# A change to a kernel

A Trainium2 kernel in raw Bass. Each change is traced through the code before it is run; then its result is given, and at the end why.

## The inputs

From the reference program:

~~~python
D_MODEL = 1024
BATCH = 1
SEQ = 256
DEPTH = 2
CHUNK = 64
PLE_DIM = 256
EPS = 1e-6
N_EVEN = (DEPTH + 1) // 2
N_ODD = DEPTH // 2
MIX_WIDTH = D_MODEL
A_HEADS = 8
A_HEAD_DIM = MIX_WIDTH // 2 // A_HEADS
A_WIDTH = A_HEADS * A_HEAD_DIM
GMLP_BLOCK = 128
B_WIDTH = MIX_WIDTH - A_WIDTH
CONV_W = 3
AB_IN = 2 * A_WIDTH + 3 * B_WIDTH
C_HEAD_DIM = 128
C_HEADS = D_MODEL // C_HEAD_DIM
C_WIDTH = C_HEADS * C_HEAD_DIM
D_FF = ((8 * D_MODEL // 3 + 127) // 128) * 128
N_EXPERTS = 8
TOP_K = 2
E_FF = 7 * D_MODEL // 2
kernel_name = "hybrid_gmlp_shortconv_hgrn2_moe_trunk"
_drawn_inputs = setup_inputs
def setup_inputs(seed: int = 0) -> dict:
    key = jax.random.key(seed)
    ks = iter(jax.random.split(key, 32))
    f32 = jnp.float32
    def nrm(shape, scale):
        return jax.random.normal(next(ks), shape, f32) * scale
    return {
        "x": nrm((BATCH, SEQ, D_MODEL), 1.0),
        "p": nrm((DEPTH, BATCH, SEQ, PLE_DIM), 1.0),
        "norm_g": 1.0 + nrm((DEPTH, 4, D_MODEL), 0.1),
        "w_in_ab": nrm((N_EVEN, D_MODEL, AB_IN), D_MODEL ** -0.5),
        "a_ln_g": 1.0 + nrm((N_EVEN, A_WIDTH), 0.1),
        "a_ln_b": nrm((N_EVEN, A_WIDTH), 0.1),
        "a_ws": nrm((N_EVEN, A_HEADS, GMLP_BLOCK, GMLP_BLOCK), GMLP_BLOCK ** -0.5),
        "a_bs": 1.0 + nrm((N_EVEN, A_HEADS, GMLP_BLOCK), 0.1),
        "b_conv": nrm((N_EVEN, CONV_W, B_WIDTH), CONV_W ** -0.5),
        "w_out_ab": nrm((N_EVEN, MIX_WIDTH, D_MODEL), MIX_WIDTH ** -0.5),
        "ffn_w_gu": nrm((N_EVEN, D_MODEL, 2 * D_FF), D_MODEL ** -0.5),
        "ffn_w_down": nrm((N_EVEN, D_FF, D_MODEL), D_FF ** -0.5),
        "w_in_c": nrm((N_ODD, D_MODEL, 4 * C_WIDTH), D_MODEL ** -0.5),
        "lb_param": nrm((DEPTH, C_WIDTH), 0.5),
        "c_onorm_g": 1.0 + nrm((N_ODD, C_WIDTH), 0.1),
        "w_out_c": nrm((N_ODD, C_WIDTH, D_MODEL), C_WIDTH ** -0.5),
        "w_router": nrm((N_ODD, D_MODEL, N_EXPERTS), D_MODEL ** -0.5),
        "b_router": nrm((N_ODD, N_EXPERTS), 0.01),
        "e_w_gu": nrm((N_ODD, N_EXPERTS, D_MODEL, 2 * E_FF), D_MODEL ** -0.5),
        "e_w_down": nrm((N_ODD, N_EXPERTS, E_FF, D_MODEL), E_FF ** -0.5),
        "ple_w_proj": nrm((DEPTH, PLE_DIM, D_MODEL), PLE_DIM ** -0.5),
        "ple_w_gate": nrm((DEPTH, D_MODEL, D_MODEL), D_MODEL ** -0.5),
    }
def setup_inputs(seed=0):
    import zlib
    import numpy as np
    out = dict(_drawn_inputs(seed))
    spreads = {}
    factors = {}
    for name, (base, spread) in spreads.items():
        noise = np.random.default_rng([zlib.crc32(name.encode()), seed]).standard_normal(out[name].shape)
        drawn = base * np.exp(spread * noise) if base else spread * noise
        out[name] = __import__('jax').numpy.asarray(drawn.astype(out[name].dtype))
    for name, factor in factors.items():
        out[name] = (out[name] * factor).astype(out[name].dtype)
    return out
~~~

## The kernel

This version passes the check below. Parts that the changes do not touch are left out, as marked.

~~~python
from contextlib import ExitStack
import concourse.bass as bass
from concourse import mybir
ALU = mybir.AluOpType
ACT = mybir.ActivationFunctionType
AXX = mybir.AxisListType.X
F32 = mybir.dt.float32
F32R = mybir.dt.float32r
BF16 = mybir.dt.bfloat16
I32 = mybir.dt.int32
U8 = mybir.dt.uint8
P = 128
# ... lines 13 to 16 left out
N = 512
EPS = 1e-6
V_N00, V_N02, V_N10, V_N12, V_LB0, V_LB1, V_ABS, V_CONV, V_ON, V_COLS = 0, 8, 16, 24, 32, 40, 48, 56, 68, 76
def trunk(nc, x_d, pT_d, columns_d, norm_g, w_in_ab, a_ln_g, a_ln_b, wsT_d, w_out_ab, ffn_w_gu,
          ffn_w_down, w_in_c, c_onorm_g, w_out_c, w_router, b_router, e_w_gu, e_w_down,
          ple_w_proj, ple_w_gate, out_d):
    _, SEQ, D = x_d.shape
    T = SEQ // P
    KT = D // P
    HK = KT // 2
    FF = ffn_w_down.shape[1]
    FB = FF // 256
    E = e_w_down.shape[1]
    EF = e_w_down.shape[2]
    EU = EF // N
    ITEM = 6 * EU
    CAP = 96
    MAIN = 4 * CAP
    XTRA = T * P * 2 // (CAP + 1)
    assert 3 * CAP >= T * P
# ... lines 37 to 43 left out
    G_PLE0 = G_FFN + 3 * FB
# ... lines 45 to 48 left out
    with ExitStack() as ctx:
# ... lines 50 to 66 left out
        he_last = nc.alloc_sbuf_tensor_at("he_last", [P, MAIN], F32, offset=hT_at)
        he = sb("he", [P, MAIN])
# ... lines 69 to 72 left out
        before = sb("before", [P, P], BF16)
# ... lines 74 to 90 left out
        PS = ctx.enter_context(nc.psum_tensor("PS", [P, 8, N], F32))
# ... lines 92 to 107 left out
        PAIRS = (FB - 3) // 2 - 1
# ... lines 109 to 114 left out
        selT = junk[:, :].bitcast(F32).rearrange("p (t n) -> p t n", t=T)[:, :, MAIN:N]
# ... lines 116 to 132 left out
        acc = area(0, 2).rearrange("p (t n) -> p t n", t=T)
# ... lines 134 to 149 left out
        xe = gain[:, 0:KT * CAP].rearrange("p (k c) -> p k c", c=CAP)
        xg_turned = xn[:, 0, 0:KT * CAP].rearrange("p (k c) -> p k c", c=CAP)
        ye = raw[:, 0, 0:D]
# ... lines 153 to 178 left out
        silu_done, h_ready, cur_step = sem("silu_done"), sem("h_ready"), sem("cur_step")
# ... lines 180 to 194 left out
        ye_rest = sem("ye_rest")
        go_act, go_dve = sem("go_act"), sem("go_dve")
        ye_act, sc_done, acc_done = sem("ye_act"), sem("scattered"), sem("acc_done")
# ... lines 198 to 240 left out
        def _(sp):
# ... lines 242 to 268 left out
            with sp.Fori(0, (FB - 1) // 2) as it:
# ... lines 270 to 272 left out
            load_down(G_PLE0 - 1, FB - 1)
# ... lines 274 to 303 left out
            def load_item(i, e, following):
                with sp.Fori(0, EU - 1) as u:
                    unit_gu(G_MOE + 4, e, u + 1, i * EU + u)
                    unit_down(G_MOE + 8, e, u, i * EU + u)
                if following is not None:
                    unit_gu(G_MOE + ITEM - 2, following, 0, i * EU)
                    unit_down(G_MOE + ITEM + 2, e, EU - 1, i * EU)
                else:
                    unit_down(G_MOE + ITEM - 2, e, EU - 1, i * EU)
# ... lines 313 to 336 left out
        def _(pool):
# ... lines 338 to 396 left out
            pool.memset(xg_rows[0:CAP, :], 0.0).then_inc(rows_clear, 1)
# ... lines 398 to 400 left out
            def write_rows(i):
# ... lines 402 to 404 left out
                pool.indirect_dma_start(ybuf[0:ROWS, :], bass.IndirectOffsetOnAxis(ap=dst[0:CAP, :], axis=0), yo[0:CAP, :],
                                        None, bounds_check=ROWS - 1, oob_is_err=False).then_inc(rows_written, 16)
            def fetch_rows(i, first=False):
# ... lines 408 to 413 left out
                pool.indirect_dma_start(xg_rows[0:CAP, :], None, xbuf[:, :],
                                        bass.IndirectOffsetOnAxis(ap=origin[0:CAP, :], axis=0),
# ... lines 416 to 427 left out
            pool.dma_start(acc, ybuf[0:SEQ, :].rearrange("(t p) n -> p t n", p=P)).then_inc(y_loaded, 16)
            pool.dma_start(xn[:, :, :], ybuf[SEQ:ROWS, :].rearrange("(t p) n -> p t n", p=P)).then_inc(y_loaded, 16)
            pool.wait_ge(used, last_item * (EU * 2 * RING) + (2 * (G_MOE + ITEM - 4)))
# ... lines 431 to 435 left out
        def _(pe):
# ... lines 437 to 442 left out
            def part(g, s, t, pair, h, first, last):
                for j in (2 * s, 2 * s + 1):
                    r = slice(j * N, (j + 1) * N)
                    tok = slice(t * P, (t + 1) * P)
                    m = split_matmul(PS[:, banks_of[pair][t], :], xT_hi[:, HK * h + j, tok], xT_lo[:, HK * h + j, tok],
                                     w_hi[:, g % RING, r], w_lo[:, g % RING, r],
                                     first and j == 0, last and j == HK - 1)
                return m
            def half_granule(g, pair, h, first, last, turns=0):
                for s in range(2):
                    pe.wait_ge(lo_done, turns * 2 * RING + (2 * g + s + 1))
                    for t in range(T):
                        m = part(g, s, t, pair, h, first, last)
                    m.then_inc(used, 1)
            def seg(g, pair, h, t, first, last, ready=None, closing=False, turns=0):
                if ready is not None:
                    pe.wait_ge(xT_ready, 2 * (ready + t) + h + 1)
                for s in range(2):
                    if t == 0:
                        pe.wait_ge(lo_done, turns * 2 * RING + (2 * g + s + 1))
                    m = part(g, s, t, pair, h, first, last)
# ... lines 464 to 468 left out
            def tile_by_tile(granules, ready, turn=(), closing=False, turns=0):
                for t in range(T):
                    for g, pair, h, first, last in granules:
                        if g == granules[-1][0] and t < len(turn):
                            turn[t]()
                        seg(g, pair, h, t, first, last, ready, closing and last, turns)
# ... lines 475 to 548 left out
            def ffn_turn(n, b):
                pe.wait_ge(h_ready, n)
# ... lines 551 to 607 left out
            pe.wait_ge(hT_ready, FB - 1)
            down_half(G_FFN + 13, 0, PAIRS)
            ffn_turn(FB, 4)
            down_half(G_FFN + 13, 1, PAIRS)
            ffn_last(G_PLE0 - 1, FB)
# ... lines 613 to 781 left out
            def gather(quarter):
                for k in (2 * quarter, 2 * quarter + 1):
                    for t in range(T):
                        m = pe.matmul(PS[:, GATHERED[quarter], (k % 2) * P:(k % 2) * P + CAP], xn[:, t, k * P:(k + 1) * P],
                                      sel[:, t, 0:CAP], start=(t == 0), stop=(t == T - 1), skip_group_check=True)
                m.then_inc(gat_done, 1)
            def turn_sel():
                for t in range(T):
                    m = pe.matmul(PS[0:CAP, 3, t * P:(t + 1) * P], sel16[:, t, 0:CAP], ident16[:, :], start=True, stop=True,
                                  skip_group_check=True)
                m.then_inc(tsel_psum, 1)
            def turn_rows():
                for t in range(T):
                    for a in range(2):
                        for c in range(0, CAP, 32):
# ... lines 797 to 799 left out
            def strips(bank, tokens, w, start, stop):
                for k in range(CAP // 32):
                    pe.matmul(PS[CAP:P, bank, k * P:(k + 1) * P], tokens[k], w[:, MAIN:N], start=start and k == 0, stop=stop,
                              skip_group_check=True)
                    m = pe.matmul(PS[32 * k:32 * (k + 1), bank, 0:MAIN], tokens[k], w[:, 0:MAIN], start=start, stop=stop,
# ... lines 805 to 808 left out
            def unit_gu(g, turns, sides=(0, 1), quarters=False):
                for side in sides:
                    for k in range(KT):
# ... lines 812 to 817 left out
                        m = strips(side, [xe[:, k, c:c + 32] for c in range(0, CAP, 32)],
# ... lines 819 to 821 left out
            def turned_tokens(b, block=he):
                if b < 3:
                    return [block[:, b * P + a:b * P + a + 32] for a in range(0, CAP, 32)]
                return [block[:, k * P + CAP:(k + 1) * P] for k in range(3)]
            def down_round(g, j, r, c, start, stop, block=he):
                return strips(4 + c, turned_tokens(2 * j + r, block), raw_part(g + j, r)[:, c * N:(c + 1) * N], start, stop)
            def wide_round(g, j, r, start):
# ... lines 829 to 835 left out
                def rest(k):
                    c = k % 2 * (N // 2)
                    return pe.matmul(PS[CAP:P, 4 + k // 2, c:c + N // 2], tokens[k], w[:, N + N // 2:2 * N],
# ... lines 839 to 844 left out
                bank5(2)
                rest(2)
                bank5(0)
                return bank4(2)
            def unit_down(g, n, turns, first=False):
                pe.wait_ge(hT_ready, n)
                for j in range(2):
                    for r in range(2):
                        landed(g + j, r, turns)
                        m = wide_round(g, j, r, first and j == 0 and r == 0)
                        m.then_inc(used, 1)
            def unit_down_last(g, n, turns, first=False):
                pe.wait_ge(hT_ready, n)
                for j in range(2):
                    for r in range(2):
                        landed(g + j, r, turns)
                        for c in range(2):
                            m = down_round(g, j, r, c, first and j == 0 and r == 0, True)
                        m.then_inc(used, 1)
            def last_down(g, n, turns):
                pe.wait_ge(hT_ready, n)
                for j, r, c in ((0, 0, 0), (0, 0, 1), (0, 1, 0), (0, 1, 1), (1, 0, 0), (1, 1, 0), (1, 0, 1), (1, 1, 1)):
                    if c == 0:
                        landed(g + j, r, turns)
                    m = down_round(g, j, r, c, False, j == 1 and r == 1, he_last)
                    if c == 1:
                        m.then_inc(used, 1)
                    elif j == 1 and r == 1:
                        m.then_inc(y_half, 1)
            def item(i, last, first=False):
                if first:
                    pe.wait_ge(silu_done, FB + 1)
                    unit_gu(G_MOE + 4, 0, (0,))
                else:
                    pe.wait_ge(h_ready, i * EU + (FB + 1))
                    unit_gu(G_MOE + 4, i * EU, (0,))
                if last:
                    turn_sel()
                else:
                    pe.wait_ge(sel_ready, i + 3)
                    turn_rows()
                if first:
                    pe.wait_ge(h_ready, FB + 1)
                unit_gu(G_MOE + 4, i * EU, (1,))
                pe.wait_ge(y_evac, i + 1)
                down = unit_down_last if last else unit_down
                down(G_MOE + 8, i * EU + (FB + 1), i * EU, True)
                with pe.Fori(1, EU - 1 if last else EU) as u:
                    pe.wait_ge(go_act, i * EU + u)
                    pe.wait_ge(go_dve, i * EU + u)
                    pe.wait_ge(h_ready, i * EU + u + (FB + 1))
                    unit_gu(G_MOE + 4, i * EU + u)
                    down(G_MOE + 8, i * EU + u + (FB + 1), i * EU + u)
                if last:
                    pe.wait_ge(pT_ready, 2)
                    proj_half(1, G_MOE, 0, 0, (0, 2))
                    pe.wait_ge(selT_ready, 1)
                    last_down(G_MOE + ITEM - 2, i * EU + (FB + EU), i * EU)
            warm(3)
            pe.wait_ge(xn_ready, T)
            pe.wait_ge(sel_ready, 1)
            for quarter in range(4):
                gather(quarter)
            unit_gu(G_MOE, 0, (0,), True)
            pe.wait_ge(sel_ready, 2)
            turn_rows()
            unit_gu(G_MOE, 0, (1,))
            item(0, False, True)
            pe.wait_ge(table_ready, 1)
            last_item = pe.value_load(itab[0:1, 0:1], min_val=E - 1, max_val=ITEMS - 1)
            with pe.Fori(1, last_item) as i:
                item(i, False)
            item(last_item, True)
            def scatter(t, c):
                pe.matmul(PS[:, (4, 1)[t] + c, :], selT[0:CAP, t, :], ye[0:CAP, c * N:(c + 1) * N], start=True, stop=True,
                          skip_group_check=True).then_inc(sc_done, 1)
            for c in range(2):
                pe.wait_ge(ye_act, c + 1)
                pe.wait_ge(ye_rest, c + 1)
                scatter(0, c)
            proj_half(1, G_MOE, 1, 0, (0, 2))
            for c in range(2):
                scatter(1, c)
            turn_x(4, 0, True)
            hold(6, 0)
            for t in range(T):
                for j in range(4):
                    if t == 0 and j == 2:
                        turn_x(4, 1, True)
                    seg(G_MOE + 1 + j, OUT_FINAL + j // 2, j % 2, t, j % 2 == 0, j % 2 == 1, 5 * T, j % 2 == 1)
        @block.scalar
        def _(act):
            def hi(g, turns=0):
                for s in range(2):
                    part = slice(s * HW, (s + 1) * HW)
                    if g >= RING:
                        act.wait_ge(used, turns * 2 * RING + (2 * (g - RING) + s + 1))
                    act.wait_ge(raw_full[raw_slot(g)][s], raw_count(g, turns))
                    act.activation(w_hi[:, g % RING, part], raw_part(g, s), ACT.Copy).then_inc(hi_done, 1)
            def product(g, turns=0):
                act.wait_ge(used, turns * 2 * RING + 2 * g)
            def his(a, b):
                for g in range(a, b):
                    hi(g)
            def xT_half(t, n, v, b, final=False):
                act.wait_ge(xT_psum, 2 * T * n + 2 * t + b + 1)
                if v is None:
                    act.activation(xT_hi[:, HK * b:HK * (b + 1), t * P:(t + 1) * P],
                                   PS[:, tile_bank(t, final) + b, :].rearrange("p (k c) -> p k c", k=HK),
                                   ACT.Copy).then_inc(xT_act, 1)
                    return
                for j in range(HK):
                    kt, src = HK * b + j, PS[:, tile_bank(t, final) + b, j * P:(j + 1) * P]
                    m = act.activation(xT_hi[:, kt, t * P:(t + 1) * P], src, ACT.Copy,
# ... lines 959 to 982 left out
            act.activation(sg[:, 0:1], ones[:, 0:1], ACT.Copy)
# ... lines 984 to 991 left out
            for k in range(KT):
                m = act.activation(wr[:, k, :], wr[:, k, :], ACT.Copy, scale=vcol[:, V_N12 + k:V_N12 + k + 1])
# ... lines 994 to 1001 left out
            by_tile(xb, PS[:, 2:4, :], ACT.Copy, 0, xb_ready)
            his(9, 12)
            product(G_AB + 8)
            by_tile(bg, PS[:, 6:8, :], ACT.Copy, 0, bg_ready)
            act.wait_ge(cT_psum, 1)
            act.activation(cT[:, :, 2:SEQ + 2], PS[:, 2:4, :].rearrange("p b (k s) -> p (b k) s", k=2),
                           ACT.Copy).then_inc(cT_ready, 1)
# ... lines 1009 to 1011 left out
            act.activation(xT_hi[:, HK:KT, :], ybT, ACT.Copy).then_inc(yb_act, 1)
# ... lines 1013 to 1016 left out
            act.activation(xT_hi[:, 0:HK, :], PS[:, 0:2, :].rearrange("p b (k s) -> p (b k) s", k=2),
                           ACT.Copy).then_inc(ya_act, 1)
# ... lines 1019 to 1036 left out
            def hT(n, b):
                act.wait_ge(hT_psum, n)
                act.activation(hT_hi[:, :], PS[:, b, :], ACT.Copy).then_inc(hT_act, 1)
# ... lines 1040 to 1066 left out
            hT(FB - 1, 2)
            ffn_block(1, PAIRS)
            act.wait_ge(hT_psum, FB)
            act.activation(hT_last[0], PS[:, 0, :].rearrange("p (k c) -> p k c", k=HK), ACT.Copy).then_inc(hT_act, 1)
            def pT(n):
                act.wait_ge(p_full, 16 * n)
                act.activation(pT_split[n - 1][0], pT_in.rearrange("p (k c) -> p k c", c=P), ACT.Copy).then_inc(pT_act, 1)
# ... lines 1074 to 1076 left out
            pT(1)
# ... lines 1078 to 1103 left out
            by_tile(f_nat[:, :, 0:N], PS[:, 0:2, :], ACT.Copy, 2, f_evac)
            his(59, 61)
            product(G_INC + 4)
            by_tile(f_nat[:, :, N:D], PS[:, 2:4, :], ACT.Copy, 2, f_evac)
            his(61, 62)
            product(G_INC + 6)
            by_tile(q_nat[:, :, 0:N], PS[:, 0:2, :], ACT.Copy, 2, q_evac)
# ... lines 1111 to 1116 left out
            by_tile(q_nat[:, :, N:D], PS[:, 2:4, :], ACT.Copy, 2, q_evac)
# ... lines 1118 to 1124 left out
            by_tile(iv[:, :, 0:N], PS[:, 0:2, :], ACT.Copy, 2, i_evac)
            hi(67)
            product(G_INC + 12)
            by_tile(iv[:, :, N:D], PS[:, 2:4, :], ACT.Copy, 2, i_evac)
            act.wait_ge(at_done, 6)
            act.wait_ge(met, 1)
            for a in range(0, P, 32):
                c = a // 2
                m = act.activation(attn[a:a + 16, :, :, a + 16:a + 32].rearrange("p h t n -> p (h t) n"),
                                   PS[a:a + 16, level_bank(5):level_bank(5) + 2, :].rearrange(
                                       "p b (g n) -> p (b g) n", n=P // 2)[:, :, c:c + 16], ACT.Copy)
# ... lines 1136 to 1138 left out
            for a in range(0, P, P // 2):
                c = a // 2
                act.activation(attn[a:a + 32, :, :, a + 32:a + 64].rearrange("p h t n -> p (h t) n"),
                               PS[a:a + 32, level_bank(6):level_bank(6) + 2, :].rearrange(
                                   "p b (g n) -> p (b g) n", n=P // 2)[:, :, c:c + 32], ACT.Copy)
            act.wait_ge(at_done, 8)
            act.activation(attn[0:P // 2, :, :, P // 2:P].rearrange("p h t n -> p (h t) n"),
                           PS[0:P // 2, level_bank(7):level_bank(7) + 2, :].rearrange("p b (g n) -> p (b g) n", n=P // 2),
                           ACT.Copy).then_inc(attn_ready, 1)
# ... lines 1148 to 1167 left out
            def x_columns(t):
                act.wait_ge(xT_psum, 2 * T * 5 + 2 * t + 2)
                act.activation(x_cols[:, t, HK:KT, :],
                               PS[:, tile_bank(t, False) + 1, :].rearrange("p (k c) -> p k c", k=HK), ACT.Copy).then_inc(columns_by_act, 1)
            def scale_x(t):
                act.wait_ge(rstd_ready, 3 * T + t + 1)
                act.activation(xn[:, t, :], x[:, t, :], ACT.Copy, scale=rstd(3, t)).then_inc(xn_ready, 1)
            for c in range(2):
                act.wait_ge(y_half, Y_OUTC + c + 1)
                square_psum(0, c)
            square_half(0, 0)
            square_half(0, 1)
            x_columns(0)
            for c in range(2):
                product(G_OUTC + 2 + 2 * c)
                square_psum(1, c)
            scale_x(0)
            square_half(1, 0)
            square_half(1, 1)
            x_columns(1)
            scale_x(1)
            for quarter in (0, 2):
                act.wait_ge(gat_done, quarter + 1)
                for k in (2 * quarter, 2 * quarter + 1):
                    m = act.activation(xe[:, k, :], PS[:, GATHERED[quarter], (k % 2) * P:(k % 2) * P + CAP], ACT.Copy,
                                       scale=vcol[:, V_N12 + k:V_N12 + k + 1])
                m.then_inc(xg_act, 1)
            act.wait_ge(lg_max, 1)
            act.activation(rt[:, 2 * E:4 * E], rt[:, 4 * E:6 * E], ACT.Exp).then_inc(lg_exp, 1)
            def xg(n):
                act.wait_ge(rows_turned, n)
                for k in range(HK):
                    m = act.activation(xe[:, k, :], xg_turned[:, k, :], ACT.Copy,
                                       scale=vcol[:, V_N12 + k:V_N12 + k + 1])
                m.then_inc(go_act, 1)
            def unit_silu():
                act.activation(sg[:, 0:MAIN], PS[:, 0, 0:MAIN], ACT.Silu).then_inc(silu_done, 1)
            def hi_last(j):
                for s in range(2):
                    part = slice(s * HW, (s + 1) * HW)
                    act.activation(w_hi[:, j, part], last_raw[:, j, part], ACT.Copy).then_inc(hi_done, 1)
            act.activation(wr[:, 0, 0:1], ones[:, 0:1], ACT.Silu)
            def output(g, turns):
                product(g, turns)
                banks = PS[:, 4:6, :].rearrange("p b n -> p (b n)")
                act.activation(yo[0:CAP, 0:768], banks[0:CAP, 0:768], ACT.Copy)
                for k in range(3):
                    m = act.activation(yo[32 * k:32 * (k + 1), 768:D], banks[CAP:P, 256 * k:256 * (k + 1)], ACT.Copy)
                m.then_inc(y_evac, 1)
            def item(i, last, first=False):
                product(G_MOE + 2, i * EU)
                unit_silu()
                if not first:
                    act.sem_inc(go_act, 1)
                    act.wait_ge(rows_written, i * 16)
                output(G_MOE + 4, i * EU)
                if last:
                    act.wait_ge(tsel_psum, 1)
                    act.activation(selT[0:CAP, :, :], PS[0:CAP, 3, 0:T * P].rearrange("p (t c) -> p t c", t=T),
                                   ACT.Copy).then_inc(selT_ready, 1)
                def unit(u, end):
                    product(G_MOE + 8, i * EU + u)
                    unit_silu()
                    if last and end is None:
                        pT(2)
                    if end:
                        xg(i + 1)
                    else:
                        act.sem_inc(go_act, 1)
                if last:
                    act.wait_ge(last_landed, 16 * 5)
                    for u in range(EU - 2):
                        unit(u, False)
                        hi_last(u)
                    act.wait_ge(rank_ready, 1)
                    act.wait_ge(y_loaded, 32)
                    for t in range(T):
                        act.activation(acc[:, t, :], acc[:, t, :], ACT.Copy, scale=by_rank[:, 0, t:t + 1]).then_inc(acc_scaled, 1)
                else:
                    with act.Fori(0, EU - 2) as u:
                        unit(u, False)
                unit(EU - 2, None if last else True)
            item(0, False, True)
            act.wait_ge(table_ready, 1)
            last_item = act.value_load(itab[0:1, 0:1], min_val=E - 1, max_val=ITEMS - 1)
            with act.Fori(1, last_item) as i:
                item(i, False)
            item(last_item, True)
            ended = last_item * EU + EU
            for c in range(2):
                if c == 0:
# ... lines 1259 to 1265 stand in the diff
                    square_y(t, c, acc[:, t, c * N:(c + 1) * N])
            square_acc(0)
            xT_half(0, 6, None, 0, True)
            product(G_MOE + 1, ended)
            xT_half(0, 6, None, 1, True)
            square_acc(1)
            for c in range(2):
                act.wait_ge(y_half, Y_PLE1 + c + 1)
                gate(0, c, True)
                if c == 0:
                    xT(1, 6, None, True)
            for c in range(2):
                product(G_MOE + 3 + 2 * c, ended)
                gate(1, c, True)
        @block.vector
        def _(dve):
            count = [0]
            def emit(ins):
                count[0] += 1
                ins.then_inc(dve_step, 1)
            def settle():
                dve.wait_ge(dve_step, count[0])
            def step(ins):
                emit(ins)
                settle()
            def lo_half(g, s, turns=0):
                part = slice(s * HW, (s + 1) * HW)
                dve.wait_ge(hi_done, turns * 2 * RING + (2 * g + s + 1))
                dve.tensor_tensor(w_lo[:, g % RING, part], raw_part(g, s), w_hi[:, g % RING, part].bitcast(F32),
                                  ALU.subtract).then_inc(lo_done, 1)
            def lo(g, turns=0):
                for s in range(2):
                    lo_half(g, s, turns)
            def los(a, b):
                for g in range(a, b):
                    lo(g)
            def seed(y, v):
                return dve.tensor_scalar(y.bitcast(I32), v.bitcast(I32), -0.5, float(0x5F3759DF), ALU.mult, ALU.add)
            def rsqrt(c0, c1):
                v, y, a = (nr[:, k, c0:c1] for k in range(3))
                step(seed(y, v))
                for _ in range(3):
                    step(dve.tensor_tensor(a, y, y, ALU.mult))
                    step(dve.scalar_tensor_tensor(out=a, in0=a, scalar=-0.5, in1=v, op0=ALU.mult, op1=ALU.mult))
                    step(dve.scalar_tensor_tensor(out=y, in0=a, scalar=1.5, in1=y, op0=ALU.add, op1=ALU.mult))
            def norm_x(n, t):
                dve.wait_ge(ss_ready, T * n + t + 1)
                dve.tensor_scalar(mean("x", n, t), ss[:, 4 + t:5 + t], EPS, None, ALU.add).then_inc(mean_ready, 1)
            def norm_halves(t):
                dve.wait_ge(ss_ready, 3 * T + 2 * t + 2)
                dve.tensor_scalar(mean("x", 3, t), ss[:, t:t + 1], ss[:, T + t:T + t + 1], EPS, ALU.add,
                                  ALU.add).then_inc(mean_ready, 1)
            def weigh_y(t, c, gains, src):
                dve.wait_ge(gain_full, 16 * {1: 1, 2: 2, 4: 3, 5: 4}[gains])
                m = dve.tensor_tensor(yx[:, t, c, :] if gains == 5 else yg[t][:, c, :], src, gain[:, c * N:(c + 1) * N], ALU.mult)
                emit(m)
                if t == T - 1 and c == 1 and gains < 5:
                    settle()
                    dve.sem_inc(gain_free, 1)
# ... lines 1325 to 1334 stand in the diff
                    xc = x[:, t, c * N:(c + 1) * N]
                    dve.scalar_tensor_tensor(out=xc, in0=yx[:, t, c, :] if stage == 4 else yg[t][:, c, :], scalar=y_rstd(t), in1=xc,
                                             op0=ALU.mult, op1=ALU.add).then_inc(x_ready, 1)
            def xT_half(t, n, v, b, final=False):
                dve.wait_ge(xT_act, 2 * T * (5 if final else n) + 2 * t + b + 1)
                if v is None:
                    part = (slice(None), slice(HK * b, HK * (b + 1)), slice(t * P, (t + 1) * P))
                    dve.tensor_tensor(xT_lo[part], PS[:, tile_bank(t, final) + b, :].rearrange("p (k c) -> p k c", k=HK),
                                      xT_hi[part].bitcast(F32), ALU.subtract).then_inc(xT_ready, 1)
                    return
                for j in range(HK):
                    kt, src = HK * b + j, PS[:, tile_bank(t, final) + b, j * P:(j + 1) * P]
                    dst, up = xT_lo[:, kt, t * P:(t + 1) * P], xT_hi[:, kt, t * P:(t + 1) * P].bitcast(F32)
                    m = dve.scalar_tensor_tensor(out=dst, in0=src, scalar=vcol[:, v + kt:v + kt + 1],
                                                 in1=up, op0=ALU.mult, op1=ALU.subtract)
                m.then_inc(xT_ready, 1)
            def xT(t, n, v, final=False):
                for b in range(2):
                    xT_half(t, n, v, b, final)
            dve.memset(cT[:, :, 0:2], 0.0)
            dve.wait_ge(columns_full, 16)
            xT(0, 0, V_N00)
            los(0, 3)
            xT(1, 0, V_N00)
            lo(3)
            norm_x(0, 0)
            norm_x(0, 1)
            l0, l1 = vcol[:, V_LB0:V_LB0 + 8], vcol[:, V_LB1:V_LB1 + 8]
            step(dve.tensor_tensor(lbc[:, 0, :], l0, l1, ALU.max))
            step(dve.tensor_tensor(lbc[:, 2, :], l0, lbc[:, 0, :], ALU.subtract))
            step(dve.tensor_tensor(lbc[:, 3, :], l1, lbc[:, 0, :], ALU.subtract))
            dve.sem_inc(exp_ask, 1)
            dve.wait_ge(seg_in, 2)
            ii, ir, cmp = iota_c[:, :].bitcast(I32), rt[:, 0:P].bitcast(I32), rt[:, P:2 * P]
            xr_ = rt[:, 2 * P:3 * P].bitcast(I32)
            step(dve.tensor_copy(marks[:, 0:1], ir[:, 0:1]))
            for k in range(3):
                emit(dve.tensor_scalar(marks[:, k + 1:k + 2], marks[:, 0:1], (0.0, float(P), float(ROWS))[k],
                                       None, ALU.add))
            step(dve.tensor_tensor(xr_, ii, ir, ALU.bitwise_xor))
            step(dve.tensor_tensor(cmp, ii, ir, ALU.is_gt))
            step(dve.tensor_copy(rt[:, 0:P], xr_))
            step(dve.tensor_tensor(cmp, cmp, rt[:, 0:P], ALU.mult))
            for lv in range(7):
                dve.tensor_scalar(seg[:, lv, :], cmp, float(2 ** lv), None, ALU.is_ge)
            step(dve.tensor_copy(rt[:, 0:P], ii))
            step(dve.tensor_copy(iota_c[:, :], rt[:, 0:P]))
            emit(dve.tensor_copy(ident16[:, :], ident[:, :]))
            dve.wait_ge(exp_done, 1)
            step(dve.tensor_tensor(lbc[:, 2, :], lbc[:, 0, :], lbc[:, 1, :], ALU.add))
            step(dve.reciprocal(lbc[:, 3, :], lbc[:, 2, :]))
            step(dve.tensor_tensor(lbc[:, 0, :], lbc[:, 0, :], lbc[:, 3, :], ALU.mult))
# ... lines 1387 to 1455 left out
            stats_y(0, 0)
# ... lines 1457 to 1462 left out
            stats_y(0, 1)
# ... lines 1464 to 1470 left out
            def hidden(n, b):
# ... lines 1472 to 1476 left out
                m.then_inc(h_ready, 1)
# ... lines 1478 to 1501 left out
            hT(FB - 1, 2)
            ffn_block(1, PAIRS)
            dve.wait_ge(hT_act, FB)
            dve.tensor_tensor(hT_last[1], PS[:, 0, :].rearrange("p (k c) -> p k c", k=HK), hT_last[0].bitcast(F32),
                              ALU.subtract).then_inc(hT_ready, 1)
            def pT(n):
                dve.wait_ge(pT_act, n)
                up, low = pT_split[n - 1]
                dve.tensor_tensor(low, pT_in.rearrange("p (k c) -> p k c", c=P), up.bitcast(F32),
                                  ALU.subtract).then_inc(pT_ready, 1)
# ... lines 1512 to 1519 left out
            pT(1)
# ... lines 1521 to 1523 left out
            stats_y(1, 0)
# ... lines 1525 to 1530 left out
            stats_y(1, 1)
# ... lines 1532 to 1570 left out
            def meet_diagonal():
# ... lines 1572 to 1576 left out
                settle()
# ... lines 1578 to 1646 left out
            stats_y(2, 0)
# ... lines 1648 to 1655 left out
            stats_y(2, 1)
# ... lines 1657 to 1666 left out
            settle()
# ... lines 1668 to 1673 left out
            settle()
# ... lines 1675 to 1687 left out
            for t in range(T):
                m = dve.tensor_scalar(sel[:, t, 0:CAP], iota_c[:, 0:CAP], 1.0, slot[:, t * E:t * E + 1], ALU.add, ALU.is_equal)
# ... lines 1690 to 1694 left out
            for k in range(2):
                emit(dve.tensor_scalar(overs[k], PS[:, 4, 0:E], float((k + 1) * CAP), None, ALU.is_gt))
            settle()
            for quarter in (1, 3):
                dve.wait_ge(gat_done, quarter + 1)
                for k in (2 * quarter, 2 * quarter + 1):
                    m = dve.tensor_scalar(xe[:, k, :], PS[:, GATHERED[quarter], (k % 2) * P:(k % 2) * P + CAP],
# ... lines 1702 to 1715 left out
            def compare():
                for t in range(T):
                    m = dve.tensor_scalar(sel16[:, t, 0:CAP], iota_c[:, 0:CAP], cur[:, 0, t:t + 1], None, ALU.is_equal)
                m.then_inc(sel_ready, 1)
            def turn_xg(n):
                dve.wait_ge(x_rows, n * 16)
                for to in range(0, P, 32):
                    for of in range(0, CAP, 32):
# ... lines 1724 to 1735 left out
            def unit_hidden(n):
                dve.wait_ge(silu_done, n)
                dve.wait_ge(hT_ready, n - 1)
                dve.tensor_tensor(hh[:, 0:MAIN], sg[:, 0:MAIN], PS[:, 1, 0:MAIN], ALU.mult).then_inc(h_ready, 1)
            def unit_turn(n, finished=None, block=he):
                dve.wait_ge(h_ready, n)
                if finished is not None:
                    dve.wait_ge(used, finished)
                for to in range(0, P, 32):
                    for of in range(0, P, 32):
                        m = dve.transpose(block[to:to + 32, :].rearrange("p (b c) -> p b c", c=P)[:, :, of:of + 32],
                                          hh[of:of + 32, 0:MAIN].rearrange("p (b c) -> p b c", c=P)[:, :, to:to + 32])
# ... lines 1748 to 1754 left out
            def tables():
# ... lines 1756 to 1781 left out
                step(dve.scalar_tensor_tensor(out=ordinal[0], in0=ordinal[1], scalar=2.0, in1=ordinal[0], op0=ALU.mult,
                                              op1=ALU.add))
                step(dve.tensor_scalar(ordinal[0], ordinal[0], float(CAP), None, ALU.mult))
                step(dve.tensor_tensor(which, whiches[0], whiches[1], ALU.add))
                step(dve.tensor_tensor(named, which, iota_c[:, 0:E].unsqueeze(1).broadcast_to([P, XTRA, E]), ALU.mult))
                step(dve.tensor_reduce(head[:, 2:2 + XTRA], named, AXX, ALU.add))
                further, further_rank = (v[:, :, E + 1:E + 1 + XTRA] for v in (row, row_rank))
                for v, extra in ((slot.rearrange(tE, t=T), tab[0][:, :, E + 1:E + 1 + XTRA]),
                                 (gates.rearrange(tE, t=T), tab[1][:, :, E + 1:E + 1 + XTRA]), (rows, further),
                                 (row_ranks, further_rank)):
                    step(dve.tensor_tensor(moved, v.unsqueeze(1).broadcast_to(every),
                                           which.unsqueeze(2).broadcast_to(every), ALU.mult))
                    step(dve.tensor_reduce(extra.rearrange("p t j -> p j t"), moved, AXX, ALU.add))
                passed = ordinal[0].unsqueeze(1).broadcast_to([P, T, XTRA])
                emit(dve.tensor_tensor(further, further, passed, ALU.add))
                step(dve.tensor_tensor(tab[0][:, :, E + 1:E + 1 + XTRA], tab[0][:, :, E + 1:E + 1 + XTRA], passed,
                                       ALU.subtract))
                dve.tensor_copy(itab[0:1, 0:2 + XTRA], head[0:1, :]).then_inc(table_ready, 1)
            def rank_gates(last_item):
                dve.wait_ge(rows_psum, last_item + 1)
                dve.wait_ge(dst_ready, last_item + 1)
                emit(dve.tensor_copy(cur[:, 0, :].unsqueeze(2), tab[1][:, :, bass.ds(last_item + 1, 1)]))
                step(dve.tensor_tensor(part_gate, gates, rank, ALU.mult))
                step(dve.tensor_reduce(by_rank[:, 1, :], part_gate.rearrange(tE, t=T), AXX, ALU.add))
                step(dve.tensor_tensor(part_gate, gates, part_gate, ALU.subtract))
                step(dve.tensor_reduce(by_rank[:, 0, :], part_gate.rearrange(tE, t=T), AXX, ALU.add))
                dve.sem_inc(rank_ready, 1)
            def add_rows():
                for t in range(T):
                    dve.wait_ge(acc_scaled, t + 1)
                    dve.scalar_tensor_tensor(out=acc[:, t, :], in0=xn[:, t, :], scalar=by_rank[:, 1, t:t + 1],
                                             in1=acc[:, t, :], op0=ALU.mult, op1=ALU.add).then_inc(acc_done, 1)
                dve.wait_ge(acc_done, T)
            def next_rows(i):
                dve.wait_ge(rows_psum, i + 1)
                dve.wait_ge(dst_ready, i + 1)
                dve.tensor_scalar(held[0:CAP, :], PS[0:CAP, 3, 0:1], marks[0:CAP, 3:4], None, ALU.add).then_inc(rows_held, 1)
                select(i + 2)
                dve.wait_ge(cur_step, i + 2)
                compare()
            def item(i, last):
                if not last:
                    dve.wait_ge(rows_psum, i + 2)
                    dve.tensor_scalar(origin[0:CAP, :], PS[0:CAP, 3, 1:2], float(SEQ), None, ALU.add).then_inc(src_ready, 1)
                def unit(u, end):
                    unit_hidden(i * EU + u + (FB + 2))
                    if end:
                        xg(i + 1)
                    else:
                        dve.sem_inc(go_dve, 1)
                    if end:
                        dve.wait_ge(rows_held, i + 1)
                        dve.wait_ge(rows_written, i * 16 + 16)
                        dve.tensor_copy(dst[0:CAP, :], held[0:CAP, :]).then_inc(dst_ready, 1)
                    if last and end is None:
                        unit_turn(i * EU + u + (FB + 2), None, he_last)
                        pT(2)
                    else:
                        unit_turn(i * EU + u + (FB + 2), (i * EU + u) * (2 * RING) + 2 * (G_MOE + 10))
                if last:
                    rank_gates(i)
                if last:
                    for u in range(EU - 2):
                        unit(u, False)
                        lo_last(u)
                    add_rows()
                else:
                    with dve.Fori(0, EU - 2) as u:
                        unit(u, False)
                    turn_xg(i + 1)
                unit(EU - 2, None if last else True)
                if not last:
                    unit_hidden(i * EU + EU + (FB + 1))
                    dve.sem_inc(go_dve, 1)
            def last_turn(i):
                unit_turn(i * EU + (FB + 1), (i * EU - 1) * (2 * RING) + 2 * (G_MOE + 10))
            dve.wait_ge(used, 2 * (G_MOE + 4))
            unit_hidden(FB + 1)
            next_rows(0)
            unit_turn(FB + 1)
            tables()
            item(0, False)
            dve.wait_ge(table_ready, 1)
            last_item = dve.value_load(itab[0:1, 0:1], min_val=E - 1, max_val=ITEMS - 1)
            with dve.Fori(1, last_item) as i:
                next_rows(i)
                last_turn(i)
                item(i, False)
            last_turn(last_item)
            item(last_item, True)
            ended = last_item * EU + EU
            for c in range(2):
                if c == 0:
# ... lines 1875 to 1881 stand in the diff
                for c in range(2):
                    dve.wait_ge(sc_done, 2 * t + c + 1)
# ... lines 1884 to 1901 stand in the diff
            embed_half(1, 0, 1)
            embed(1, 1)
_INS = ["x", "p", "norm_g", "w_in_ab", "a_ln_g", "a_ln_b", "a_ws", "a_bs", "b_conv", "w_out_ab", "ffn_w_gu",
        "ffn_w_down", "w_in_c", "lb_param", "c_onorm_g", "w_out_c", "w_router", "b_router", "e_w_gu", "e_w_down",
        "ple_w_proj", "ple_w_gate"]
_LAID_OUT = ["x", "pT", "columns", "norm_g", "w_in_ab", "a_ln_g", "a_ln_b", "a_wsT", "w_out_ab", "ffn_w_gu",
             "ffn_w_down", "w_in_c", "c_onorm_g", "w_out_c", "w_router", "b_router", "e_w_gu", "e_w_down",
             "ple_w_proj", "ple_w_gate"]
def granules(w, sides=1, columns=512):
    n, rows, m = w.shape
    w = w.reshape(n, 2, 4, P, sides, m // sides // columns, columns)
    w = w.transpose(0, 5, 1, 3, 2, 4, 6)
    return w.reshape(n, 2 * m // sides // columns, P, 4 * sides * columns)
def expert_granules(w):
    n, rows, m = w.shape
    w = w.reshape(n, 2, 4, P, 2, m // 1024, 512)
    w = w.transpose(0, 5, 4, 1, 3, 2, 6)
    return w.reshape(n, 4 * (m // 1024), P, GW)
def kernel(**inputs):
    import numpy as _np
    import concourse.bacc as _bacc
    from concourse import mybir as _mybir
    from concourse.bass_utils import run_bass_kernel_spmd as _run
    data = {name: _np.asarray(inputs[name]) for name in _INS}
    for name in ("w_in_ab", "w_out_ab", "w_in_c", "w_out_c", "ple_w_gate"):
        data[name] = granules(data[name]).reshape(-1, P, GW)
    data["ffn_w_gu"] = granules(data["ffn_w_gu"], 2, 256).reshape(-1, P, GW)
    data["e_w_gu"] = expert_granules(data["e_w_gu"][0])
    data["columns"] = _np.concatenate([data["norm_g"][:, ::2].reshape(-1, P), data["lb_param"].reshape(-1, P),
                                       data["a_bs"].reshape(-1, P), data["b_conv"].reshape(-1, P)]).T
    data["a_wsT"] = data["a_ws"][0].transpose(2, 0, 1)
    data["pT"] = data["p"][:, 0].reshape(2, -1, P, 2).transpose(0, 2, 3, 1).reshape(2, P, -1)
    data["w_router"] = data["w_router"][0].reshape(-1, P, data["w_router"].shape[2]).transpose(1, 0, 2)
    nc = _bacc.Bacc("TRN2", target_bir_lowering=False, num_devices=1)
    arrays, args = {}, []
    for name in _LAID_OUT:
        a = _np.ascontiguousarray(data[name])
        arrays[f"in_{name}"] = a
        args.append(nc.dram_tensor(f"in_{name}", a.shape, _mybir.dt.from_np(a.dtype), kind="ExternalInput").ap())
    out = nc.dram_tensor("out_0", inputs["x"].shape, _mybir.dt.float32, kind="ExternalOutput").ap()
    trunk(nc, *args, out)
    r = _run(nc, [arrays], core_ids=[0])
    return r.results[0]["out_0"]
~~~

## The check

Each version is built for the chip and then run in the instruction-level simulator with its race detector on. The run must end, and the outputs must be finite and agree with the reference within bounds. A version can fail by a data race, a semaphore race, a deadlock, NaN or inf, wrong values, a read of memory that it has not written, or a refusal by the build. The simulator fills memory that was never written with NaN and refuses most reads of bytes that still belong to an earlier tile.

## Change 1, to the kernel above

~~~diff
--- before.py
+++ after.py
@@ -1259,7 +1259,8 @@
                     act.wait_ge(y_half, Y_MOE + 1)
                 else:
                     product(G_MOE, ended)
-                act.activation(ye[0:CAP, c * N:c * N + MAIN], PS[0:CAP, 4 + c, 0:MAIN], ACT.Copy).then_inc(ye_act, 1)
+                act.activation(ye[0:CAP, c * N:c * N + MAIN], PS[0:CAP, 4 + c, 0:MAIN], ACT.Copy)
+                act.activation(ye[64:CAP, c * N + MAIN:(c + 1) * N], PS[CAP:P, 4 + c, 2 * P:3 * P], ACT.Copy).then_inc(ye_act, 1)
             def square_acc(t):
                 for c in range(2):
                     act.wait_ge(acc_done, T + 2 * t + c + 1)
@@ -1325,10 +1326,12 @@
             def weigh_psum(t, c, gains):
                 dve.wait_ge(y_squared, 2 * T * {1: 0, 2: 1, 4: 2}[gains] + 2 * t + c + 1)
                 weigh_y(t, c, gains, PS[:, 4 + 2 * t + c, :])
-            def stats_y(k, t):
+            def stats_y(k, t, meanwhile=None):
                 dve.wait_ge(y_squared, 2 * T * k + 2 * t + 2)
                 dve.tensor_scalar(mean("y", k, t), ss[:, t:t + 1], ss[:, T + t:T + t + 1], EPS, ALU.add,
                                   ALU.add).then_inc(mean_ready, 1)
+                if meanwhile is not None:
+                    meanwhile()
                 dve.wait_ge(y_rstd_ready, T * k + t + 1)
             def add_y(stage, t):
                 for c in range(2):
@@ -1875,7 +1878,7 @@
                     dve.wait_ge(y_half, Y_MOE + 1)
                 else:
                     dve.wait_ge(used, ended * 2 * RING + 2 * G_MOE)
-                for k in range(3):
+                for k in range(2):
                     m = dve.tensor_copy(ye[32 * k:32 * (k + 1), c * N + MAIN:(c + 1) * N], PS[CAP:P, 4 + c, k * P:(k + 1) * P])
                 m.then_inc(ye_rest, 1)
             def add_acc(t):
@@ -1884,18 +1887,19 @@
                     part = acc[:, t, c * N:(c + 1) * N]
                     dve.scalar_tensor_tensor(out=part, in0=PS[:, (4, 1)[t] + c, :], scalar=cur[:, 0, t:t + 1], in1=part,
                                              op0=ALU.mult, op1=ALU.add).then_inc(acc_done, 1)
-            def weigh_acc(t):
-                for c in range(2):
-                    dve.wait_ge(acc_done, T + 2 * t + c + 1)
-                    weigh_y(t, c, 5, acc[:, t, c * N:(c + 1) * N])
+            def weigh_acc(t, c):
+                dve.wait_ge(acc_done, T + 2 * t + c + 1)
+                weigh_y(t, c, 5, acc[:, t, c * N:(c + 1) * N])
             add_acc(0)
-            weigh_acc(0)
-            stats_y(3, 0)
+            weigh_acc(0, 0)
+            stats_y(3, 0, lambda: weigh_acc(0, 1))
+            settle()
             add_y(4, 0)
             add_acc(1)
             xT(0, 6, None, True)
-            weigh_acc(1)
-            stats_y(3, 1)
+            weigh_acc(1, 0)
+            stats_y(3, 1, lambda: weigh_acc(1, 1))
+            settle()
             add_y(4, 1)
             embed_half(1, 0, 0)
             xT(1, 6, None, True)
~~~

### Trace

1. The diff, hunk by hunk.
- Hunk 1 (ScalarE tail): the `ye_act` increment moves from the `0:MAIN` copy to a new copy. It reads `PS[CAP:P, 4 + c, 2 * P:3 * P]` and writes `ye[64:CAP, c * N + MAIN:(c + 1) * N]`. Banks 4 and 5.
- Hunk 2 (VectorE): `stats_y` gains a `meanwhile` call between the `mean_ready` increment and the `y_rstd_ready` wait.
- Hunk 3 (VectorE tail): the `ye_rest` loop drops k = 2. Banks 4 and 5, partitions 96:128.
- Hunk 4 (VectorE tail): `weigh_acc` is split by c, half 1 runs inside `stats_y`, and `settle()` is added before each `add_y(4, t)`. It touches `acc`, `yx`, `gain`, `acc_done`, `dve_step`.

2. Numbers. SEQ = 256, T = 2, CAP = 96, MAIN = 384, N = 512, D = 1024. `PS[CAP:P]` is partitions 96:128, the fourth quadrant. `ye` is `raw[:, 0, 0:D]` in SBUF.

3. Shapes and legality of the new copy. For c = 0 the output is `ye[64:96, 384:512]` and the input `PS[96:128, 4, 256:384]`. For c = 1 they are `ye[64:96, 896:1024]` and `PS[96:128, 5, 256:384]`. Both sides are 32 by 128. ScalarE may read PSUM and write SBUF. Both operands start on a quadrant boundary, 96 and 64, and each takes its partitions from dim 0. The partition shift is the one the removed k = 2 copy made: `ye[32*2:32*3]` from columns `2*P:3*P`.

4. Is `ye[0:96, :]` still fully written before `scatter` reads it? For each c, ScalarE writes rows 0:96 at columns c·512 to c·512 + 384, and rows 64:96 at the last 128 columns. VectorE writes rows 0:32 and 32:64 at the last 128 columns, from source columns 0:128 and 128:256. The union is 96 by 512 with no overlap. `strips` writes the source with `pe.matmul(PS[CAP:P, bank, k * P:(k + 1) * P], ...)` for k = 0, 1, 2, so columns 256:384 hold written data. Coverage and values match the earlier version.

5. Semaphore counts. `ye_act` still rises once per c, to 1 and then 2. `ye_rest` also rises once per c, now on the k = 1 copy. TensorE waits `ye_act >= c + 1` and `ye_rest >= c + 1` before `scatter(0, c)`. The first ScalarE copy no longer carries an increment. The Trainium skill, "PSUM — Partial Sum Buffer", calls the ScalarE queue strict FIFO and says an attached update fires on completion of its instruction. The increment sits on the later copy in that FIFO, so no fault is claimed here, though the cover is now indirect.

6. Is the new read ordered after TensorE's writes? For c = 0 ScalarE waits `y_half >= Y_MOE + 1`. `last_down` raises it on the round (1, 1, 0), the last write to bank 4. For c = 1 `product(G_MOE, ended)` waits on `used`, raised on (1, 1, 1), the last write to bank 5. Both new reads follow those waits. The overwrite of banks 4 and 5 by `scatter(0, c)` waits for `ye_act`, which the new read itself raises, so that side is closed as well.

7. Which bank and quadrant does each engine touch after those waits? Before the change ScalarE read `PS[0:CAP, 4 + c, 0:MAIN]`, quadrants 0, 1 and 2. VectorE read `PS[CAP:P, 4 + c, ...]`, quadrant 3 alone. The two engines shared the bank but never a quadrant. After the change ScalarE also reads partitions 96:128 of bank 4 + c, at columns 256:384, while VectorE reads partitions 96:128 of the same bank at columns 0:128 and 128:256.

8. Does any wait separate these two readers? Trip c = 0:
- ScalarE: `act.wait_ge(y_half, Y_MOE + 1)`, the `0:MAIN` copy, then the new quadrant 3 copy.
- VectorE: `dve.wait_ge(y_half, Y_MOE + 1)`, then two quadrant 3 copies.

Both engines are released by the same increment. ScalarE does not wait on `ye_rest`, and VectorE does not wait on `ye_act`; only TensorE waits on those. Trip c = 1 has the same form: ScalarE waits `used >= ended * 2 * RING + 2 * G_MOE` through `product`, and VectorE waits for that identical value. Neither loop contains a wait on the other engine, and TensorE raises the `y_half` and `used` counts they wait for in `last_down`, before it waits on `ye_act` or `ye_rest`, so no chain through TensorE links the two reads either.

9. Does a read against a read at disjoint columns matter? The same skill page states that two different engines on one bank and 32-partition quadrant at once raise `PSUM_COLLISION`. It includes a ScalarE read with a VectorE read, and it includes disjoint columns. Different quadrants of one bank run clean, which covers the earlier split. The 384-column ScalarE copy may delay the new read past VectorE's two copies, but that is timing and not an ordering. The pair is unordered on every schedule: a PSUM bank conflict on bank 4, quadrant 3, and again on bank 5.

10. `stats_y` callers. Calls with k = 0, 1, 2 pass no `meanwhile` and are unchanged. For k = 3, t = 0, `stats_y` waits `y_squared >= 14`. ScalarE's `square_acc(0)` needs `acc_done >= 3` and `>= 4`. `add_rows` brings `acc_done` to 2 and `add_acc(0)` to 4, both issued before. For t = 1 the values are 16, 5 and 6, supplied by `add_acc(1)`. `weigh_acc(t, 1)` waits for 4 or 6, already issued by VectorE itself. No cycle forms.

11. Is `yx[:, t, 1, :]` complete before `add_y` reads it? `weigh_y` does `emit(m)`, which counts on `dve_step`. The added `settle()` waits for the full count before `add_y(4, t)`, so both halves have finished. With gains = 5 the `gain_free` branch is skipped by `gains < 5`, as before. `weigh_acc` only reads `acc` and `gain`, both SBUF, beside ScalarE's read of `acc` in `square_y`. Its neighbour, the `mean` instruction, touches `ss` and `mean("y", 3, t)`. The definitions of `yx` and `mean` are left out. The line or lines between the `for c` of `add_y` and `xc = ...` are left out too.

12. Weighing. Hunks 2 and 4 close on the `acc_done` waits and the added `settle()`. Coverage of `ye` and all semaphore counts hold, and the TensorE sides of banks 4 and 5 are closed by `y_half`, `used` and `ye_act`. The one fault is the new ScalarE read of `PS[CAP:P, 4 + c, 2 * P:3 * P]`, unordered against VectorE's reads of that bank and quadrant. It is first met at c = 0 on bank 4. The indirect cover of the first ScalarE copy in step 5 ranks below it. The forecast is a data race in the form of a PSUM bank conflict.

Verdict before the run: it fails with a data race (chance of passing: 27 in 100).

### Result

The version failed with a data race.

~~~text
PsumBankConflict: PSUM bank conflict (core 0): Activation READ(PS) and the earlier DVE READ(PS) both use PSUM bank 4, partitions 96-127, and nothing orders them: the earlier instruction is DVE instruction #1647 and engine Activation is only synchronized with DVE instructions through #1645.
Prior Instruction I-7691 : DVE TensorCopy out=[dt.float32@raw_set+196992:[[6144, 32], [1, 128]]] in=[dt.float32@PS_set+395392:[[4096, 32], [1, 128]]]  update:S[ye_rest]++1
Current Instruction I-6173 : ACT Activation out=[dt.float32@raw_set+393600:[[6144, 32], [1, 128]]] in=[dt.float32@PS_set+395520:[[4096, 32], [1, 128]], 0, 1, 0] func=ActivationFunctionType.Copy  update:S[ye_act]++1
~~~

## Trying a fix

Steps 7 to 9 found this fault: the added ScalarE read I-6173 and VectorE copy I-7691, instruction #1647, use bank 4, partitions 96-127, while Activation is synchronized only through #1645. The new read needs a wait on `ye_rest`, which also covers bank 5.

~~~diff
--- before.py
+++ after.py
@@ -1261,4 +1261,5 @@
                     product(G_MOE, ended)
                 act.activation(ye[0:CAP, c * N:c * N + MAIN], PS[0:CAP, 4 + c, 0:MAIN], ACT.Copy)
+                act.wait_ge(ye_rest, c + 1)
                 act.activation(ye[64:CAP, c * N + MAIN:(c + 1) * N], PS[CAP:P, 4 + c, 2 * P:3 * P], ACT.Copy).then_inc(ye_act, 1)
             def square_acc(t):
~~~

Each `ye_rest` increment sits on VectorE's k = 1 copy, so the wait for c + 1 puts both VectorE reads of bank 4 + c before ScalarE's. VectorE reaches them on `y_half` or `used` alone, so no wait cycle forms, and no count changes. The remaining risk is a second fault in the split `weigh_acc`, which the first could hide; `acc_done` and `settle()` appear to cover it. Chance of passing: 91 in 100.

The patched version passed the check.

The run confirms that the `ye_rest` wait removes the conflict on bank 4 and leaves none on bank 5; the patched version was not run on a chip. The patch cures the fault and keeps every part of the change. It gives up the overlap of ScalarE's quadrant 3 copy with VectorE's two copies, while the `0:MAIN` copy may still overlap them. The split `weigh_acc` passed with the rest.

## Why change 1 failed

The rule is in the Trainium skill, "PSUM — Partial Sum Buffer": two engines must not touch one bank and 32-partition quadrant at once, reads against reads and disjoint columns included. Before the change ScalarE read only `PS[0:CAP, 4 + c, 0:MAIN]`, so no quadrant was shared. On a chip, overlapping reads raise `PSUM_COLLISION` and mostly return wrong data, by the same page; overlap here is not run.

The trace in hindsight. The forecast of the trace was right, and steps 7 to 9 decided it. One sentence of step 11 is false: no line is left out between the `for c` of `add_y` and `xc = ...`, since the hunk ends on `for c in range(2):` at line 1334 and the printed kernel resumes on the next line with `xc = ...`. It had no bearing on the verdict. The bank 5 conflict was not reached in the failing run, which stopped at bank 4. Step 5's doubt about the first ScalarE copy is settled for the check: the patched version leaves `ye_act` on the later copy and passes. Steps 10 and 11 rested partly on left-out definitions of `square_y`, `mean` and `yx`; the patched version keeps `meanwhile` and both `settle()` calls, which settles them for the check. Step 6 took `Y_MOE` and the `used` count on trust, and the pass bears them out for the check.

To carry over. When a PSUM evacuation copy moves from VectorE to ScalarE or back, list the bank and 32-partition quadrant that each engine reads or writes. If both now access one quadrant of a bank, even at disjoint columns, look for a wait that orders one access after the other, directly or through a third engine; a common wait on TensorE does not order them.
